# A change to a kernel

A Trainium2 kernel in Tile for eight cores. Each change is traced through the code before it is run; then its result is given, and at the end why.

## The inputs

From the reference program:

~~~python
D_MODEL = 1024
BATCH = 1
SEQ = 512
DEPTH = 1
SB_HEADS = 8
SB_HEAD_DIM = 64
SB_WIDTH = SB_HEADS * SB_HEAD_DIM
SB_BLOCK = 128
POOL_WINDOWS = (2, 4, 8, 16)
POOL_GROUPS = 4
POOL_GROUP_DIM = 64
POOL_WIDTH = POOL_GROUPS * POOL_GROUP_DIM
GM_GROUPS = 4
GM_GROUP_DIM = 64
GM_WIDTH = GM_GROUPS * GM_GROUP_DIM
GM_CHUNK = 128
N_BRANCH = 3
D_FF = 4 * D_MODEL
RMS_EPS = 1e-6
IN_SIZES = (SB_WIDTH, SB_WIDTH, SB_WIDTH, POOL_WIDTH, GM_WIDTH, GM_WIDTH, N_BRANCH * D_MODEL)
D_IN = sum(IN_SIZES)
IN_SPLITS = tuple(int(s) for s in np.cumsum(IN_SIZES)[:-1])
kernel_name = "hybrid_stickbreak_pool_gmlp_block"
_drawn_inputs = setup_float32
def setup_float32(seed: int = 0) -> dict:
    key = jax.random.key(0)
    ks = jax.random.split(key, 18)
    def nrm(k, shape, scale):
        return jax.random.normal(k, shape, jnp.float32) * scale
    def gain(k, shape):
        return 1.0 + 0.05 * jax.random.normal(k, shape, jnp.float32)
    return {
        "x": nrm(ks[0], (BATCH, SEQ, D_MODEL), 1.0),
        "w_in": nrm(ks[1], (DEPTH, D_MODEL, D_IN), D_MODEL ** -0.5),
        "w_pool": nrm(ks[2], (DEPTH, POOL_GROUPS, POOL_GROUP_DIM, POOL_GROUP_DIM), POOL_GROUP_DIM ** -0.5),
        "pool_scale": gain(ks[3], (DEPTH, POOL_WIDTH)),
        "gm_gain": gain(ks[4], (DEPTH, GM_WIDTH)),
        "w_spatial": nrm(ks[5], (DEPTH, GM_GROUPS, GM_CHUNK, GM_CHUNK), GM_CHUNK ** -0.5),
        "b_spatial": gain(ks[6], (DEPTH, GM_GROUPS, GM_CHUNK)),
        "w_br_sb": nrm(ks[7], (DEPTH, SB_WIDTH, D_MODEL), SB_WIDTH ** -0.5),
        "w_br_pool": nrm(ks[8], (DEPTH, POOL_WIDTH, D_MODEL), POOL_WIDTH ** -0.5),
        "w_br_gm": nrm(ks[9], (DEPTH, GM_WIDTH, D_MODEL), GM_WIDTH ** -0.5),
        "w_out": nrm(ks[10], (DEPTH, D_MODEL, D_MODEL), D_MODEL ** -0.5),
        "g_mix_pre": gain(ks[11], (DEPTH, D_MODEL)),
        "g_mix_post": gain(ks[12], (DEPTH, D_MODEL)),
        "g_ff_pre": gain(ks[13], (DEPTH, D_MODEL)),
        "g_ff_post": gain(ks[14], (DEPTH, D_MODEL)),
        "w_ff_in": nrm(ks[15], (DEPTH, D_MODEL, D_FF), D_MODEL ** -0.5),
        "w_ff_out": nrm(ks[16], (DEPTH, D_FF, D_MODEL), D_FF ** -0.5),
    }
def setup_float32(seed=0):
    import zlib
    import numpy as np
    out = dict(_drawn_inputs(seed))
    spreads = {}
    factors = {'gm_gain': 4.758, 'b_spatial': 3.078}
    for name, (base, spread) in spreads.items():
        noise = np.random.default_rng([zlib.crc32(name.encode()), seed]).standard_normal(out[name].shape)
        drawn = base * np.exp(spread * noise) if base else spread * noise
        out[name] = __import__('jax').numpy.asarray(drawn.astype(out[name].dtype))
    for name, factor in factors.items():
        out[name] = (out[name] * factor).astype(out[name].dtype)
    return out
def setup_inputs():
    return {k: jnp.asarray(v).astype(jnp.bfloat16) for k, v in setup_float32(0).items()}
~~~

## The kernel

This version passes the check below.

~~~python
import numpy as np
import ml_dtypes
from concourse import mybir, bass
from concourse import replica_groups as rg
BF = mybir.dt.bfloat16
F32 = mybir.dt.float32
AF = mybir.ActivationFunctionType
OP = mybir.AluOpType
ET = mybir.EngineType
GROUPS = [list(range(8))]
EPS = 1e-6
S8 = ("core_a", "core_b", "hbm")
LNSET = "natural_log_exp_and_others"
GESET = "gelu_apprx_tanh_and_others"
def input_shard_spec():
    return {
        "x": (None, S8, None),
        "w_spatial": (None, None, "hbm", None),
        "b_spatial": (None, None, "hbm"),
        "w_br_sb": (None, None, S8),
        "w_br_pool": (None, None, S8),
        "w_br_gm": (None, None, S8),
        "w_out": (None, S8, None),
        "w_ff_in": (None, None, S8),
        "w_ff_out": (None, S8, None),
    }
def pool_bands():
    b = np.zeros((2, 80, 4, 64), np.float32)
    for v in range(2):
        for g in range(4):
            w = 2 ** (g + 1)
            for t in range(64):
                n = min(t + 1, w) if v == 0 else w
                b[v, t + 17 - w:t + 17, g, t] = 1.0 / n
                b[v, t + 16, g, t] -= 1.0
    return b.astype(ml_dtypes.bfloat16)
def kernel(tc, ins, outs):
    nc = tc.nc
    with tc.sbuf_pool(name="sb", bufs=1) as sb, tc.psum_pool(name="ps", bufs=1) as pp:
        with tc.manual_schedule(engines={ET.PE, ET.Activation, ET.DVE, ET.SP}):
            body(tc, nc, ins, outs[0], sb, pp)
def body(tc, nc, ins, out, sb, pp):
    V, A, G, T, SP = nc.vector, nc.scalar, nc.gpsimd, nc.tensor, nc.sync
    def bank(i, shape, dt=F32):
        return pp.tile(shape, dt, tag=f"b{i}", name=f"b{i}")
    def st(shape, dt, name):
        return sb.tile(shape, dt, name=name)
    def mm(out, lhsT, rhs, start, stop):
        return T.matmul(out, lhsT, rhs, start=start, stop=stop, skip_group_check=True)
    def after(load, dep):
        tc.add_manual_dep(load.ins, dep.ins.name, mybir.DependencyInfo(mybir.DependencyClass.Sync, mybir.DependencyReason.DATA), reason="order")
    def gather(dst, src, pat, stream, **kw):
        with tc.collective(replica_groups=GROUPS, shared_outs=[dst], sems=1, stream=stream) as cc:
            inc = cc.remote_dma_broadcast_einops(dst, src, remote_sem=cc.sems[0], **pat, **kw)
            cc.wait_inc(cc.sems[0], inc, acquire=[dst])
        return cc.last_trigger
    gr1 = st([8, 128], BF, "gr1")
    A.dma_start(out=gr1[:], in_=ins["g_mix_pre"][0].rearrange("(k p) -> k p", p=128))
    A.preload_act_table_set(LNSET)
    xs = st([64, 1024], BF, "xs")
    SP.dma_start(out=xs[:], in_=ins["x"][0])
    wr = ins["w_in"][0].rearrange("(k p) n -> p k n", p=128)
    wqk = st([128, 8, 128], BF, "wqk")
    wv = st([128, 8, 64], BF, "wv")
    wuv = st([128, 8, 512], BF, "wuv")
    SP.dma_start(out=wuv[:, 0:4], in_=wr[:, 0:4, 1792:2304])
    SP.dma_start(out=wuv[:, 4:8], in_=wr[:, 4:8, 1792:2304])
    pid = nc.partition_id()
    SP.dma_start(out=wqk[:, :, 0:64], in_=wr[:, :, bass.ds(pid * 64, 64)])
    SP.dma_start(out=wqk[:, :, 64:128], in_=wr[:, :, bass.ds(pid * 64 + 512, 64)])
    gr = st([20, 128], BF, "gr")
    for i, nm in enumerate(("g_mix_post", "g_ff_pre")):
        SP.dma_start(out=gr[8 * i:8 * i + 8], in_=ins[nm][0].rearrange("(k p) -> k p", p=128))
    for i, nm in enumerate(("pool_scale", "gm_gain")):
        SP.dma_start(out=gr[16 + 2 * i:18 + 2 * i], in_=ins[nm][0].rearrange("(k p) -> k p", p=128))
    wsp = st([64, 4, 128], BF, "wsp")
    bd = st([128, 2, 128], BF, "bd")
    bb = st([128, 2, 64], BF, "bb")
    ident = st([128, 128], BF, "ident")
    dum = st([128, 512], BF, "dum")
    V.memset(dum[:], 0.0)
    pdum = bank(4, [128, 512])
    def dummies(n, b=None):
        p = pdum if b is None else bank(b, [128, 512])
        for i in range(n):
            mm(p[:], dum[:, 0:128], dum[:], True, True)
    G.memset(ident[:], 0.0)
    G.affine_select(out=ident[:], in_=ident[:], compare_op=OP.not_equal, fill=1.0, base=0, pattern=[[-1, 128]], channel_multiplier=1)
    epst = st([128, 1], F32, "epst")
    V.memset(epst[:], 4 * EPS)
    negm = st([128, 128], BF, "negm")
    G.memset(negm[:], 0.0)
    G.affine_select(out=negm[:], in_=negm[:], compare_op=OP.is_gt, fill=-1e30, base=0, pattern=[[1, 128]], channel_multiplier=-1)
    negu = st([128, 128], BF, "negu")
    G.memset(negu[:], -1.0)
    G.affine_select(out=negu[:], in_=negu[:], compare_op=OP.is_ge, fill=0.0, base=0, pattern=[[-1, 128]], channel_multiplier=1)
    causal = st([64, 192], BF, "causal")
    G.memset(causal[:], 1.0)
    G.affine_select(out=causal[:], in_=causal[:], compare_op=OP.is_ge, fill=0.0, base=-64, pattern=[[1, 192]], channel_multiplier=-1)
    nones = st([128, 128], BF, "nones")
    V.memset(nones[:], -1.0)
    ones = st([128, 128], BF, "ones")
    V.memset(ones[:], 1.0)
    hT = st([128, 8, 528], BF, "hT")
    V.memset(hT[:, :, 0:16], 0.0)
    qT = st([128, 512], BF, "qT")
    kT = st([128, 512], BF, "kT")
    vz = st([128, 4, 128], BF, "vz")
    V.memset(qT[64:128], 0.0)
    V.memset(kT[64:128], 0.0)
    V.memset(bd[:], 0.0)
    V.memset(vz[:], 0.0)
    ss2 = st([64, 2], F32, "ss2")
    scr = st([64, 1024], BF, "scr")
    A.activation(scr[:, 0:512], xs[:, 0:512], AF.Square, accum_out=ss2[:, 0:1])
    V.scalar_tensor_tensor(out=scr[:, 512:1024], in0=xs[:, 512:1024], scalar=1.0, in1=xs[:, 512:1024], op0=OP.mult, op1=OP.mult, accum_out=ss2[:, 1:2])
    pg1 = bank(1, [128, 8], BF)
    dummies(3)
    T.transpose(pg1[:], gr1[:], ident[0:8, 0:8])
    g1 = st([128, 8], F32, "g1")
    ssx = st([64, 1], F32, "ssx")
    V.tensor_tensor(ssx[:], ss2[:, 0:1], ss2[:, 1:2], OP.add)
    eps1 = st([64, 1], F32, "eps1")
    V.memset(eps1[:], EPS)
    rsx = st([64, 1], F32, "rsx")
    A.activation(rsx[:], ssx[:], AF.Ln, bias=eps1[:], scale=1.0 / 1024)
    A.activation(rsx[:], rsx[:], AF.Exp, scale=-0.5)
    A.preload_act_table_set(GESET)
    pw = bank(6, [64, 2, 4, 64], BF)
    V.tensor_copy(g1[:], pg1[:])
    dg = st([64, 64], BF, "dg")
    V.tensor_scalar(out=dg[:], in0=ident[0:64, 0:64], scalar1=rsx[:], scalar2=None, op0=OP.mult)
    px = bank(0, [128, 8, 64])
    for k in range(8):
        mm(px[:, k], xs[:, 128 * k:128 * k + 128], dg[:], True, True)
    dummies(1)
    hsr = st([128, 8, 64], BF, "hsr")
    for c in range(2):
        s = slice(4 * c, 4 * c + 4)
        ev1 = V.tensor_tensor(hsr[:, s], px[:, s], g1[:, s].unsqueeze(2).to_broadcast([128, 4, 64]), OP.mult)
        trig = gather(hT[:, s, 16:528], hsr[:, s], dict(repeat="R p k f -> S p k (R f)"), f"h{c}")
    ev = st([128, 2, 8, 256], BF, "ev")
    V.memset(ev[:], 0.0)
    wp = st([128, 8, 256], BF, "wp")
    after(SP.dma_start(out=wv[:], in_=wr[:, :, bass.ds(pid * 64 + 1024, 64)]), ev1)
    SP.dma_start(out=wsp[:], in_=ins["w_spatial"][0].rearrange("g t p -> t g p"))
    SP.dma_start(out=wp[:], in_=wr[:, :, 1536:1792])
    for h in range(2):
        SP.dma_start(out=bb[64 * h:64 * h + 64],
                     in_=ins["b_spatial"][0].rearrange("(t h) s -> h t s", h=2)[h].partition_broadcast(64))
        SP.dma_start(out=bd[64 * h:64 * h + 64, :, 64 * h:64 * h + 64],
                     in_=ins["w_pool"][0].rearrange("(t h) c d -> h c t d", h=2)[h])
    pband = st([80, 4, 64], BF, "pband")
    bands = nc.inline_tensor(pool_bands())
    SP.dma_start(out=pband[:], in_=bands[bass.ds((pid + 7) // 8, 1)].rearrange("v s g t -> s (v g) t"))
    wg = st([128, 3, 8, 128], BF, "wg")
    hp = st([128, 8, 80], BF, "hp")
    with tc.issue_after(trig.ins):
        G.tensor_copy(hp[:, :, 16:80], hsr[:])
    puv = bank(2, [128, 128 + 256])
    pu, pvv = puv[:, 0:128], puv[0:64, 128:384]
    mm(pu[:, 0:64], wuv[:, 0, 0:128], hsr[:, 0], True, False)
    for k in range(8):
        mm(pvv, hsr[:, k], wuv[:, k, 256:512], False, k == 7)
    for k in range(8):
        for t in range(2):
            if k or t:
                mm(pu[:, 64 * t:64 * t + 64], wuv[:, k, 128 * t:128 * t + 128], hsr[:, k], False, k == 7)
    pgv = bank(5, [128, 20], BF)
    T.transpose(pgv[:], gr[:], ident[0:20, 0:20])
    pxo = bank(1, [128, 8, 64], BF)
    for k in range(8):
        T.transpose(pxo[:, k], xs[:, 128 * k:128 * k + 128], ident[0:64, 0:64])
    gu = st([128, 128], F32, "gu")
    gvv = st([64, 256], F32, "gvv")
    A.activation(gvv[:], pvv, AF.Gelu_apprx_tanh)
    A.activation(gu[:], pu, AF.Gelu_apprx_tanh)
    A.preload_act_table_set(LNSET)
    sv = st([64, 1], F32, "sv")
    scv = st([64, 256], F32, "scv")
    V.scalar_tensor_tensor(out=scv[:], in0=gvv[:], scalar=1.0, in1=gvv[:], op0=OP.mult, op1=OP.mult, accum_out=sv[:])
    rsv = st([64, 1], F32, "rsv")
    A.activation(rsv[:], sv[:], AF.Ln, bias=eps1[:], scale=1.0 / 256)
    A.activation(rsv[:], rsv[:], AF.Exp, scale=-0.5)
    pq = [bank(7, [128, 256]), bank(0, [128, 256])]
    for k in range(8):
        for i in (1, 0):
            mm(pq[i][:], wqk[:, k], hT[:, k, 16 + 256 * i:272 + 256 * i], k == 0, k == 7)
    A.activation(qT[0:64, 256:512], pq[1][0:64], AF.Copy, scale=0.125)
    A.activation(kT[0:64, 256:512], pq[1][64:128], AF.Copy)
    V.tensor_copy(kT[0:64, 0:256], pq[0][64:128])
    kev = V.tensor_scalar(out=qT[0:64, 0:256], in0=pq[0][0:64], scalar1=0.125, scalar2=None, op0=OP.mult)
    vn = st([64, 256], BF, "vn")
    vop = V.tensor_scalar(out=vn[:], in0=gvv[:], scalar1=rsv[:], scalar2=None, op0=OP.mult)
    vall = st([64, 8, 256], BF, "vall")
    gather(vall[:], vn[:], dict(repeat="R p f -> S p R f"), "vn")
    vch = st([64, 2, 256], BF, "vch")
    after(SP.dma_start(out=wg[:, 2], in_=wr[:, :, bass.ds(pid * 128 + 2304 + 2048, 128)]), vop)
    gvec = st([128, 20], F32, "gvec")
    V.tensor_copy(gvec[:], pgv[:])
    gpost, g2, psc, gmgain = gvec[:, 0:8], gvec[:, 8:16], gvec[:, 16:18], gvec[:, 18:20]
    xo = st([128, 8, 64], BF, "xo")
    V.tensor_copy(xo[:], pxo[:])
    gpg2 = st([128, 8], F32, "gpg2")
    V.tensor_tensor(gpg2[:], gpost, g2, OP.mult)
    xg2 = st([128, 8, 64], F32, "xg2")
    G.tensor_tensor(xg2[:], xo[:], g2.unsqueeze(2).to_broadcast([128, 8, 64]), OP.mult)
    G.tensor_copy(vch[:], vall[:, bass.ds((pid // 2) * 2, 2)])
    G.tensor_copy(hp[:, :, 0:16], hT[:, :, bass.ds(pid * 64, 16)])
    units = {0: [(2, 256, 512, 0), (3, 384, 512, 256)],
             1: [(1, 256, 512, 0), (0, 256, 512, 256)],
             2: [(0, 0, 256, 0), (1, 128, 256, 256)]}
    width = {0: 384, 1: 512, 2: 384}
    z = {}
    E = st([128, 3, 512], F32, "E")
    L = st([128, 3, 512], BF, "L")
    at = st([128, 3, 512], BF, "at")
    for b in range(3):
        z[b] = bank(3 + b, [128, width[b]])
        first = True
        for (j, t0, t1, o) in units[b]:
            mm(z[b][:, o:o + t1 - t0], kT[:, 128 * j:128 * j + 128], qT[:, t0:t1], first, False)
            first = False
            if t0 <= 128 * j < t1:
                oo = o + 128 * j - t0
                mm(z[b][:, oo:oo + 128], ident[:], negm[:], False, False)
    def softplus(b):
        w = width[b]
        A.activation(E[:, b, 0:w], z[b][:], AF.Exp)
        A.activation(E[:, b, 0:w], E[:, b, 0:w], AF.Ln, bias=1.0)
        return V.scalar_tensor_tensor(out=L[:, b, 0:w], in0=E[:, b, 0:w], scalar=44.0, in1=z[b][:], op0=OP.min, op1=OP.max)
    def prob(b):
        A.activation(at[:, b, 0:width[b]], z[b][:], AF.Exp)
    wvp = bank(1, [128, 4, 64])
    for n in range(4):
        for k in range(8):
            mm(wvp[:, n], hT[:, k, 16 + 128 * n:144 + 128 * n], wv[:, k], n == 0 and k == 0, k == 7)
    wst = st([64, 2, 4, 64], BF, "wst")
    for m in range(2):
        for g in range(4):
            T.transpose(pw[:, m, g], wsp[:, g, 64 * m:64 * m + 64], ident[0:64, 0:64])
    l0 = softplus(0)
    for m in range(2):
        V.tensor_tensor(wst[:, m], pw[:, m], causal[:, bass.ds((pid % 2) * 64 + 64 - 64 * m, 64)].unsqueeze(1).to_broadcast([64, 4, 64]), OP.mult)
    after(SP.dma_start(out=wg[:, 0], in_=wr[:, :, bass.ds(pid * 128 + 2304, 128)]), kev)
    SP.dma_start(out=wg[:, 1], in_=wr[:, :, bass.ds(pid * 128 + 2304 + 1024, 128)])
    mm(z[0][:, 256:384], negu[:], L[:, 0, 256:384], False, True)
    mm(z[0][:, 128:256], nones[:], L[:, 0, 256:384], False, False)
    mm(z[0][:, 0:256], negu[:], L[:, 0, 0:256], False, True)
    l1 = softplus(1)
    V.tensor_copy(vz[:, :, 0:64], wvp[:])
    prob(0)
    pmx = bank(2, [128, 2, 64])
    for g in range(4):
        q = slice(64 * (g % 2), 64 * (g % 2) + 64)
        for m in range(2):
            mm(pmx[q, g // 2], vch[:, m, 64 * g:64 * g + 64], wst[:, m, g], g < 2 and m == 0, m == 1)
    ppl = bank(0, [80, 256])
    def pproj(k0, k1):
        for k in range(k0, k1):
            mm(ppl[:], hp[:, k], wp[:, k], k == 0, k == 7)
    pproj(0, 5)
    for (o, own) in ((0, False), (256, True)):
        mm(z[1][:, o + 128:o + 256], nones[:], L[:, 0, 256:384], False, False)
        mm(z[1][:, o:o + 256], nones[:], L[:, 0, 0:256], False, False)
        if own:
            mm(z[1][:, o:o + 256], nones[:], L[:, 1, 0:256], False, False)
        mm(z[1][:, o:o + 256], negu[:], L[:, 1, o:o + 256], False, True)
    pproj(5, 8)
    l2 = softplus(2)
    prob(1)
    gm_ = st([128, 2, 64], F32, "gm_")
    gmt = st([128, 2, 64], BF, "gmt")
    V.tensor_tensor(gm_[:], pmx[:], gmgain.unsqueeze(2).to_broadcast([128, 2, 64]), OP.mult)
    V.tensor_tensor(gm_[:], gm_[:], bb[:], OP.add)
    V.tensor_tensor(gmt[:].rearrange("p t f -> p (t f)"), gm_[:].rearrange("p t f -> p (t f)"), gu[:], OP.mult)
    opg = st([128, 4, 512], BF, "opg")
    gather(opg[:, 2:4], gmt[:], dict(repeat="R p t f -> S p t (R f)"), "gm")
    P = st([80, 256], BF, "P")
    pmb = st([128, 2, 64], BF, "pmb")
    mm(z[2][:, 256:384], negu[:], L[:, 2, 256:384], False, True)
    mm(z[2][:, 128:256], nones[:], L[:, 2, 256:384], False, False)
    mm(z[2][:, 0:256], negu[:], L[:, 2, 0:256], False, True)
    prob(2)
    A.preload_act_table_set(GESET)
    def halves(ap):
        return ap.rearrange("p k (r h f) -> p k h r f", h=2, f=32)
    hTv = halves(hT[:, :, 16:528])
    th = st([128, 2, 3, 256], BF, "th")
    sg = st([128, 3, 256], F32, "sg")
    mg = st([128, 2, 3, 256], BF, "mg")
    mT = st([128, 2, 256], BF, "mT")
    pg, br = {}, {}
    def gate(hf, b, bk, ks=(0, 8)):
        if ks[0] == 0:
            pg[hf, b] = bank(bk, [128, 8, 32])
        for k in range(*ks):
            mm(pg[hf, b][:], wg[:, b, k], hTv[:, k, hf], k == 0, k == 7)
        if ks[1] == 8:
            p = pg[hf, b][:].rearrange("p r f -> p (r f)")
            if hf == 0:
                A.activation(th[:, hf, b], p, AF.Tanh, scale=0.5)
            else:
                A.activation(sg[:, b], p, AF.Exp, scale=-1.0)
    def sigmoid(b, part=None):
        if part != 1:
            A.activation(sg[:, b], sg[:, b], AF.Ln, bias=1.0)
        if part != 0:
            A.activation(th[:, 1, b], sg[:, b], AF.Exp, scale=-1.0)
    po = bank(1, [128, 512])
    oT = st([64, 512], BF, "oT")
    osb = st([128, 4, 512], BF, "osb")
    pat_o = dict(repeat="R (p c) f -> S (R p) c f", sizes={"c": 4})
    mm(po[:, 256:512], vz[:, 2], at[:, 0, 0:256], True, False)
    mm(po[:, 384:512], vz[:, 3], at[:, 0, 256:384], False, False)
    mm(po[:, 256:512], vz[:, 1], at[:, 1, 0:256], False, False)
    mm(po[:, 256:512], vz[:, 0], at[:, 1, 256:512], False, True)
    oev0 = V.tensor_copy(oT[:, 256:512], po[0:64, 256:512])
    V.tensor_copy(P[:], ppl[:])
    gather(osb[:, :, 256:512], oT[:, 256:512], pat_o, "oa")
    gate(0, 2, 6, (0, 4))
    mm(po[:, 0:256], vz[:, 0], at[:, 2, 0:256], False, False)
    mm(po[:, 128:256], vz[:, 1], at[:, 2, 256:384], False, True)
    oev = V.tensor_copy(oT[:, 0:256], po[0:64, 0:256])
    gather(osb[:, :, 0:256], oT[:, 0:256], pat_o, "ob")
    pwin = bank(2, [128, 2, 64])
    for g in range(4):
        mm(pwin[64 * (g % 2):64 * (g % 2) + 64, g // 2], P[:, 64 * g:64 * g + 64], pband[:, g], g < 2, True)
    V.tensor_copy(pmb[:], pwin[:])
    gate(0, 2, 6, (4, 8))
    pl = bank(2, [128, 2, 64])
    for t in range(2):
        mm(pl[:, t], bd[:, t], pmb[:, t], t == 0, True)
    plm = st([128, 2, 64], BF, "plm")
    ple = V.tensor_tensor(plm[:], pl[:], psc.unsqueeze(2).to_broadcast([128, 2, 64]), OP.mult)
    gather(opg[:, 0:2], plm[:], dict(repeat="R p t f -> S p t (R f)"), "pl")
    wbs = st([128, 4, 128], BF, "wbs")
    wbp = st([128, 4, 128], BF, "wbp")
    wo = st([128, 1024], BF, "wo")
    gfb = st([128, 256], BF, "gfb")
    SP.dma_start(out=wbp[:, 2:4], in_=ins["w_br_gm"][0].rearrange("(t p) n -> p t n", p=128))
    after(SP.dma_start(out=wbs[:], in_=ins["w_br_sb"][0].rearrange("(P c) n -> P c n", c=4)), oev0)
    after(SP.dma_start(out=wbp[:, 0:2], in_=ins["w_br_pool"][0].rearrange("(t p) n -> p t n", p=128)), oev)
    SP.dma_start(out=wo[:], in_=ins["w_out"][0])
    gfsrc = ins["g_ff_post"][0].rearrange("(q c) -> q c", q=4)
    SP.dma_start(out=gfb[:], in_=gfsrc.partition_broadcast(32))
    w1 = st([128, 8, 512], BF, "w1")
    w2 = st([128, 4, 1024], BF, "w2")
    w1r = ins["w_ff_in"][0].rearrange("(k p) n -> p k n", p=128)
    w2r = ins["w_ff_out"][0].rearrange("(m p) n -> p m n", p=128)
    def load_w1(ks, dep):
        for k in ks:
            ld = SP.dma_start(out=w1[:, 2 * k:2 * k + 2], in_=w1r[:, 2 * k:2 * k + 2])
            if k == ks[0]:
                after(ld, dep)
    def load_w2(ks, dep=None):
        for k in ks:
            ld = SP.dma_start(out=w2[:, k], in_=w2r[:, k])
            if dep is not None and k == ks[0]:
                after(ld, dep)
    load_w1((0, 1), ple)
    quad = st([128, 128], F32, "quad")
    qtab = nc.inline_tensor(np.kron(np.eye(32), np.ones((4, 4))).astype(np.float32))
    SP.dma_start(out=quad[:], in_=qtab[:])
    osv, opv = halves(osb[:]), halves(opg[:])
    def branch(hf, b, bk):
        br[hf, b] = bank(bk, [128, 8, 32])
        nk = 4 if b == 0 else 2
        for k in range(nk):
            lhs = wbs[:, k] if b == 0 else wbp[:, 2 * (b - 1) + k]
            rhs = osv[:, k, hf] if b == 0 else opv[:, 2 * (b - 1) + k, hf]
            mm(br[hf, b][:], lhs, rhs, k == 0, k == nk - 1)
    def gating(hf, b):
        V.scalar_tensor_tensor(out=mg[:, hf, b], in0=th[:, hf, b], scalar=1.0 if hf == 0 else 2.0, in1=br[hf, b][:].rearrange("p r f -> p (r f)"),
                               op0=OP.add if hf == 0 else OP.mult, op1=OP.mult)
    def merge(hf):
        gating(hf, 2)
        gating(hf, 0)
        V.tensor_tensor(mg[:, hf, 2], mg[:, hf, 2], mg[:, hf, 0], OP.add)
        gating(hf, 1)
        V.tensor_tensor(mT[:, hf], mg[:, hf, 1], mg[:, hf, 2], OP.add)
    yo = st([128, 2, 8, 256], BF, "yo")
    ry = st([128, 2, 8, 8, 32], BF, "ry")
    a2a = dict(rearrange="R p n (S f) -> S p R n f")
    sq = st([128, 2, 8, 32], BF, "sq")
    yg = st([128, 2, 8, 32], F32, "yg")
    ygg = st([128, 2, 8, 32], F32, "ygg")
    rs = st([128, 2, 32], F32, "rs")
    hs = st([128, 2, 8, 32], BF, "hs")
    h2 = st([128, 2, 8, 256], BF, "h2")
    py, pss = {}, {}
    def yproj(hf, banks):
        for i in range(4):
            pn = bank(banks[i], [128, 2, 256])
            for n in (2 * i, 2 * i + 1):
                mm(pn[:, n % 2], wo[:, 128 * n:128 * n + 128], mT[:, hf], n % 2 == 0, True)
            ns = slice(2 * i, 2 * i + 2)
            if i % 2 == 0:
                A.activation(yo[:, hf, ns], pn[:], AF.Copy)
            else:
                e = V.tensor_copy(yo[:, hf, ns], pn[:])
            gather(ry[:, hf, :, ns], yo[:, hf, ns], a2a, f"y{hf}{i}")
        return e
    def ysum(hf, i, bk, cs=(0, 1)):
        if cs[0] == 0:
            py[hf, i] = bank(bk, [128, 4, 32])
        for c in cs:
            for r in range(8):
                mm(py[hf, i][:, 2 * c:2 * c + 2], ident[:], ry[:, hf, r, 4 * i + 2 * c:4 * i + 2 * c + 2], c == 0 and r == 0, r == 7)
        if cs[-1] == 0:
            return
        h = slice(4 * i, 4 * i + 4)
        A.activation(sq[:, hf, h], py[hf, i][:], AF.Square)
        V.tensor_tensor(ygg[:, hf, h], py[hf, i][:], gpg2[:, h].unsqueeze(2).to_broadcast([128, 4, 32]), OP.mult)
    def ystat(hf, bk):
        pss[hf] = bank(bk, [128, 32])
        for n in range(8):
            mm(pss[hf][:], ones[:], sq[:, hf, n], n == 0, n == 7)
        A.activation(rs[:, hf], pss[hf][:], AF.Ln, bias=epst[:], scale=1.0 / 1024)
        A.activation(rs[:, hf], rs[:, hf], AF.Exp, scale=-0.5)
    def hidden(hf):
        f = slice(32 * hf, 32 * hf + 32)
        rsb = rs[:, hf].unsqueeze(1).to_broadcast([128, 4, 32])
        hh = [slice(0, 4), slice(4, 8)]
        for s in hh:
            V.tensor_tensor(ygg[:, hf, s], ygg[:, hf, s], rsb, OP.mult)
        for c, s in enumerate(hh):
            V.tensor_tensor(hs[:, hf, s], ygg[:, hf, s], xg2[:, s, f], OP.add)
            gather(h2[:, hf, s], hs[:, hf, s], dict(repeat="R p k f -> S p k (R f)"), f"d{hf}{c}")
    x2 = st([128, 2, 2, 32, 4], BF, "x2")
    x2n = st([128, 2, 256], BF, "x2n")
    s2 = st([128, 2], F32, "s2")
    ev2 = st([128, 2], F32, "ev2")
    v2 = st([128, 2], F32, "v2")
    scr2 = st([128, 256], F32, "scr2")
    def residual(hf):
        f = slice(32 * hf, 32 * hf + 32)
        rsb = rs[:, hf].unsqueeze(1).to_broadcast([128, 8, 32])
        for i in range(2):
            h = slice(4 * i, 4 * i + 4)
            V.tensor_tensor(yg[:, hf, h], py[hf, i][:], gpost[:, h].unsqueeze(2).to_broadcast([128, 4, 32]), OP.mult)
        V.tensor_tensor(yg[:, hf], yg[:, hf], rsb, OP.mult)
        V.tensor_tensor(x2[:, hf].rearrange("p j f q -> p q j f"), yg[:, hf].rearrange("p (q j) f -> p q j f", j=2), xo[:, :, f].rearrange("p (q j) f -> p q j f", j=2), OP.add)
    def xnat(hf, bk):
        px2 = bank(bk, [128, 2, 128], BF)
        for j in range(2):
            T.transpose(px2[:, j], x2[:, hf, j].rearrange("p f q -> p (f q)"), ident[:])
        V.tensor_copy(x2n[:, hf], px2[:].rearrange("p j f -> p (j f)"))
    hid = st([128, 2, 4, 256], BF, "hid")
    rl = st([128, 2, 4, 256], BF, "rl")
    ph = {}
    def ff1(hf, b, hooks=()):
        ph[hf] = [bank(i, [128, 2, 256]) for i in b]
        order = [(k, m) for k in range(4) for m in range(4)] + [(k, m) for mp in range(2) for k in range(4, 8) for m in (2 * mp, 2 * mp + 1)]
        hooks = dict(hooks)
        for i, (k, m) in enumerate(order):
            mm(ph[hf][m // 2][:, m % 2], w1[:, k, 128 * m:128 * m + 128], h2[:, hf, k], k == 0 and m % 2 == 0, k == 7)
            if i + 1 in hooks:
                hooks[i + 1]()
    def relu(hf, i):
        A.activation(rl[:, hf, 2 * i:2 * i + 2], ph[hf][i][:], AF.Relu)
        V.tensor_tensor(hid[:, hf, 2 * i:2 * i + 2], rl[:, hf, 2 * i:2 * i + 2], rl[:, hf, 2 * i:2 * i + 2], OP.mult)
    gate(0, 0, 7)
    branch(0, 2, 3)
    gate(0, 1, 0)
    A.preload_act_table_set(LNSET)
    branch(0, 0, 4)
    branch(0, 1, 5)
    merge(0)
    gate(1, 2, 1, (0, 6))
    dep = yproj(0, (2, 6, 7, 0))
    load_w1((2, 3), dep)
    load_w2((0, 1))
    gate(1, 2, 1, (6, 8))
    sigmoid(2)
    gate(1, 0, 3)
    ysum(0, 0, 4, (0,))
    gate(1, 1, 5, (0, 2))
    ysum(0, 0, 4, (1,))
    gate(1, 1, 5, (2, 4))
    sigmoid(0)
    ysum(0, 1, 2)
    gate(1, 1, 5, (4, 8))
    ystat(0, 0)
    sigmoid(1)
    branch(1, 2, 1)
    branch(1, 0, 7)
    branch(1, 1, 6)
    dummies(4, 0)
    gating(1, 2)
    hidden(0)
    gating(1, 0)
    G.tensor_tensor(mg[:, 1, 2], mg[:, 1, 2], mg[:, 1, 0], OP.add)
    gating(1, 1)
    V.tensor_tensor(mT[:, 1], mg[:, 1, 1], mg[:, 1, 2], OP.add)
    dep = yproj(1, (3, 5, 0, 1))
    load_w2((2, 3), dep)
    residual(0)
    def hook1():
        ysum(1, 0, 3)
        ysum(1, 1, 5)
    ff1(0, (7, 6), ((20, hook1), (24, lambda: relu(0, 0)), (26, lambda: ystat(1, 0))))
    hidden(1)
    relu(0, 1)
    yp0 = st([128, 2, 8, 32, 4], BF, "yp0")
    yp1 = st([128, 2, 2, 8, 16, 4], BF, "yp1")
    rec0 = st([128, 2, 8, 128], BF, "rec0")
    rec1 = st([128, 2, 2, 8, 64], BF, "rec1")
    pf = {}
    sf = st([128, 2, 2], F32, "sf")
    fg = st([128, 2, 2, 128], F32, "fg")
    ff = st([128, 2], F32, "ff")
    e2e = dict(rearrange="R p (S x) -> S p R x")
    def collect(hf, sl):
        own, others = ev[sl, hf, 0], ev[sl, hf, 1:8]
        with tc.collective(replica_groups=GROUPS, shared_outs=[others], sems=1, stream=f"f{hf}{sl.start}") as cc:
            for arm in tc.SwitchCoreId([ET.Pool]):
                rank = arm.logical % 8
                node = arm.node_id_4
                def phys(r):
                    return rg.logical_to_physical_core_id(arm.logical - rank + r, node)
                if rank:
                    peer = rg.CoreAddress.from_physical(phys(0))
                    cc.remote_dma(ev[sl, hf, rank], own, remote_sem=cc.sems[0], pid=peer.pnc, routing_id=peer.rid,
                                  dma_engine_mask=rg.get_dma_mask_from_physical(arm.pa.phys, phys(0)))
                else:
                    cc.wait_entry_barrier(synchronizes=[others])
                    total = sum(rg.get_dma_mask_from_physical(phys(r), arm.pa.phys).bit_count() for r in range(1, 8))
                    cc.wait_inc(cc.sems[0], total, acquire=[others])
    ov = out[0].rearrange("(r h s) (q j) -> h (s q) r j", r=8, h=2, q=4)
    ALL = slice(0, 128)
    def evac(eng, dst, pn, f):
        o, i = dst.rearrange("p s f q -> p q s f"), pn[:].rearrange("p q (s f) -> p q s f", f=f)
        if eng is V:
            return V.tensor_copy(o, i)
        else:
            return A.activation(o, i, AF.Copy)
    def ff2a(j, banks, engs):
        pn = [bank(b, [128, 2, 256]) for b in banks]
        order = [(qp, m) for mp in range(2) for qp in range(2) for m in (2 * mp, 2 * mp + 1)] if j == 0 else [(qp, m) for qp in range(2) for m in range(4)]
        for qp, m in order:
            for q in range(2):
                n = 4 * qp + 2 * q + j
                mm(pn[qp][:, q], w2[:, m, 128 * n:128 * n + 128], hid[:, 0, m], m == 0 and q == 0, m == 3)
            if m == 3:
                evac(engs[qp], yp0[:, j, :, :, 2 * qp:2 * qp + 2], pn[qp], 32)
        gather(rec0[:, j], yp0[:, j].rearrange("p s f q -> p (s f q)"), e2e, f"e{j}")
    def ff2b(c, j, banks, engs):
        w = 4 // len(banks)
        for b in range(len(banks)):
            pn = bank(banks[b], [128, w, 128])
            for m in range(4):
                for q in range(w):
                    n = 2 * (b * w + q) + j
                    mm(pn[:, q], w2[:, m, 128 * n:128 * n + 128], hid[:, 1, m].rearrange("p (r f) -> p r f", f=32)[:, :, 16 * c:16 * c + 16],
                       m == 0 and q == 0, m == 3)
            e = evac(engs[b], yp1[:, c, j, :, :, b * w:b * w + w], pn, 16)
        gather(rec1[:, c, j], yp1[:, c, j].rearrange("p s f q -> p (s f q)"), e2e, f"e{c}{j}")
        return e
    def ffsum(key, j, bk, sl, src):
        pf[key, j] = bank(bk, [128, 128])
        for r in range(8):
            mm(pf[key, j][sl], src[:, r], ident[:], r == 0, r == 7)
        hf = key[0]
        A.activation(scr2[sl, 0:128], pf[key, j][sl], AF.Square, accum_out=sf[sl, hf, j:j + 1])
        V.tensor_tensor(fg[sl, hf, j], pf[key, j][sl], gfb[sl, 128 * j:128 * j + 128], OP.mult)
    def final(hf, sl, engs, last):
        psf = bank(7, [128, 1])
        for j in range(2):
            mm(psf[sl], quad[sl, sl], sf[sl, hf, j:j + 1], j == 0, j == 1)
        A.activation(ff[sl, hf:hf + 1], psf[sl], AF.Ln, bias=ev2[sl, hf:hf + 1], scale=1.0 / 1024)
        A.activation(ff[sl, hf:hf + 1], ff[sl, hf:hf + 1], AF.Exp, scale=-0.5)
        V.scalar_tensor_tensor(out=ev[sl, hf, 0], in0=fg[sl, hf].rearrange("p j i -> p (j i)"), scalar=ff[sl, hf:hf + 1], in1=x2n[sl, hf], op0=OP.mult, op1=OP.add)
        collect(hf, sl)
        n = 8 // len(engs)
        for i, eng in enumerate(engs):
            ld = eng.dma_start(out=ov[hf, sl, n * i:n * i + n], in_=ev[sl, hf, n * i:n * i + n])
            after(ld, last)
    ff2a(0, (1, 2), (A, V))
    xnat(0, 4)
    residual(1)
    ff1(1, (7, 0), ((24, lambda: relu(1, 0)),))
    relu(1, 1)
    xnat(1, 4)
    for hf in range(2):
        A.activation(scr2[:], x2n[:, hf], AF.Square, accum_out=s2[:, hf:hf + 1])
    ff2a(1, (6, 1), (V, A))
    ps2 = bank(4, [128, 2])
    mm(ps2[:], quad[:], s2[:], True, True)
    V.tensor_scalar(out=v2[:], in0=ps2[:], scalar1=1.0 / 1024, scalar2=EPS, op0=OP.mult, op1=OP.add)
    V.scalar_tensor_tensor(out=ev2[:], in0=v2[:], scalar=EPS, in1=v2[:], op0=OP.mult, op1=OP.mult)
    C0, C1 = slice(0, 64), slice(64, 128)
    ff2b(0, 0, (3,), (V,))
    ffsum((0,), 0, 2, ALL, rec0[:, 0])
    ff2b(0, 1, (5,), (A,))
    ffsum((0,), 1, 6, ALL, rec0[:, 1])
    ff2b(1, 0, (0,), (V,))
    last = ff2b(1, 1, (1, 3), (A, V))
    ffsum((1, 0), 0, 4, C0, rec1[:, 0, 0])
    final(0, ALL, (SP,), last)
    ffsum((1, 0), 1, 4, C0, rec1[:, 0, 1])
    final(1, C0, (SP,), last)
    ffsum((1, 1), 0, 2, C1, rec1[:, 1, 0])
    ffsum((1, 1), 1, 5, C1, rec1[:, 1, 1])
    final(1, C1, (SP, A), last)
~~~

## The check

Each version is built for the chip and then run in the instruction-level simulator with its race detector on. The run must end, and the outputs must be finite and agree with the reference within bounds. A version can fail by a data race, a semaphore race, a deadlock, NaN or inf, wrong values, a read of memory that it has not written, or a refusal by the build. The simulator fills memory that was never written with NaN and refuses most reads of bytes that still belong to an earlier tile. Tile gives a tile its slot at its first write; tiles of one tag take their slots in the order in which the code first writes them, while other ready work may be reordered; a deadlock over slots is found when the kernel is built.

## Change 1, to the kernel above

~~~diff
--- before.py
+++ after.py
@@ -462,9 +462,10 @@
         V.tensor_tensor(hid[:, hf, 2 * i:2 * i + 2], rl[:, hf, 2 * i:2 * i + 2], rl[:, hf, 2 * i:2 * i + 2], OP.mult)
     gate(0, 0, 7)
     branch(0, 2, 3)
-    gate(0, 1, 0)
+    gate(0, 1, 0, (0, 4))
+    branch(0, 0, 4)
+    gate(0, 1, 0, (4, 8))
     A.preload_act_table_set(LNSET)
-    branch(0, 0, 4)
     branch(0, 1, 5)
     merge(0)
     gate(1, 2, 1, (0, 6))
@@ -473,33 +474,33 @@
     load_w2((0, 1))
     gate(1, 2, 1, (6, 8))
     sigmoid(2)
-    gate(1, 0, 3)
+    gate(1, 0, 3, (0, 6))
     ysum(0, 0, 4, (0,))
-    gate(1, 1, 5, (0, 2))
+    gate(1, 0, 3, (6, 8))
     ysum(0, 0, 4, (1,))
-    gate(1, 1, 5, (2, 4))
+    branch(1, 2, 1)
+    ysum(0, 1, 2)
     sigmoid(0)
-    ysum(0, 1, 2)
-    gate(1, 1, 5, (4, 8))
+    branch(1, 0, 7)
+    gating(1, 2)
     ystat(0, 0)
-    sigmoid(1)
-    branch(1, 2, 1)
-    branch(1, 0, 7)
-    branch(1, 1, 6)
-    dummies(4, 0)
-    gating(1, 2)
-    hidden(0)
+    gate(1, 1, 5)
     gating(1, 0)
     G.tensor_tensor(mg[:, 1, 2], mg[:, 1, 2], mg[:, 1, 0], OP.add)
+    hidden(0)
+    branch(1, 1, 6)
+    dummies(3, 0)
+    sigmoid(1)
     gating(1, 1)
     V.tensor_tensor(mT[:, 1], mg[:, 1, 1], mg[:, 1, 2], OP.add)
-    dep = yproj(1, (3, 5, 0, 1))
-    load_w2((2, 3), dep)
-    residual(0)
+    def hook0():
+        dep = yproj(1, (3, 5, 1, 6))
+        load_w2((2, 3), dep)
+        residual(0)
     def hook1():
         ysum(1, 0, 3)
         ysum(1, 1, 5)
-    ff1(0, (7, 6), ((20, hook1), (24, lambda: relu(0, 0)), (26, lambda: ystat(1, 0))))
+    ff1(0, (7, 0), ((8, hook0), (20, hook1), (24, lambda: relu(0, 0)), (26, lambda: ystat(1, 1))))
     hidden(1)
     relu(0, 1)
     yp0 = st([128, 2, 8, 32, 4], BF, "yp0")
@@ -577,11 +578,11 @@
             ld = eng.dma_start(out=ov[hf, sl, n * i:n * i + n], in_=ev[sl, hf, n * i:n * i + n])
             after(ld, last)
     ff2a(0, (1, 2), (A, V))
-    xnat(0, 4)
+    xnat(0, 6)
     residual(1)
     ff1(1, (7, 0), ((24, lambda: relu(1, 0)),))
     relu(1, 1)
-    xnat(1, 4)
+    xnat(1, 6)
     for hf in range(2):
         A.activation(scr2[:], x2n[:, hf], AF.Square, accum_out=s2[:, hf:hf + 1])
     ff2a(1, (6, 1), (V, A))
@@ -596,10 +597,10 @@
     ffsum((0,), 1, 6, ALL, rec0[:, 1])
     ff2b(1, 0, (0,), (V,))
     last = ff2b(1, 1, (1, 3), (A, V))
+    final(0, ALL, (SP,), last)
     ffsum((1, 0), 0, 4, C0, rec1[:, 0, 0])
-    final(0, ALL, (SP,), last)
-    ffsum((1, 0), 1, 4, C0, rec1[:, 0, 1])
+    ffsum((1, 0), 1, 6, C0, rec1[:, 0, 1])
+    ffsum((1, 1), 0, 2, C1, rec1[:, 1, 0])
     final(1, C0, (SP,), last)
-    ffsum((1, 1), 0, 2, C1, rec1[:, 1, 0])
     ffsum((1, 1), 1, 5, C1, rec1[:, 1, 1])
     final(1, C1, (SP, A), last)
~~~

### Trace

1. Hunks in order.
- Hunk 1: `gate(0, 1, 0)` is split into k 0–3 and k 4–7 (b0), with `branch(0, 0, 4)` (b4) between them, ahead of the `LNSET` preload.
- Hunk 2: reorders the hf=1 gates, branches, gatings, sigmoids, `ysum(0,…)`, `ystat(0, 0)` and `hidden(0)`; `dummies(3, 0)`. `yproj(1)` now uses b3, b5, b1, b6 and moves, with `load_w2((2, 3))` and `residual(0)`, into a hook after matmul 8 of `ff1(0)`. `ff1(0)` uses b7, b0; `ystat(1)` uses b1.
- Hunk 3: both `xnat` calls go from b4 to b6.
- Hunk 4: `final(0)` moves before `ffsum((1, 0), 0, 4)`; `ffsum((1, 0), 1)` uses b6; `ffsum((1, 1), 0, 2)` moves before `final(1, C0)`.

2. Rule for the walk. Each tag `b{i}` has one slot, and PE, ACT, DVE and SP run under `manual_schedule`. A new tile needs every reader of the previous tile of its tag done. The question per bank: does a reader stand, on its own queue, behind something that needs the new tile? Pool carries the gather triggers and is not in the manual set.

3. Hunk 1. `pg[0,1]` is created when `ks[0] == 0` and reused for (4, 8); start is `k == 0` only. The interleaved start lands in b4, and the Trainium skill (PSUM — Partial Sum Buffer) states that a first matmul clears bits only in its own bank, so b0's partial sum survives. The previous b4 tile `z[1]` was last read by `prob(1)`, far earlier. The Tanh is issued inside `gate(0,1,0,(4,8))`, still before the `LNSET` preload. `merge(0)` follows all three branches and all three Tanh writes of `th[:,0]`.

4. SBUF producers and consumers in hunk 2's new order.
- `gating(1,2)` needs `th[:,1,2]` (`sigmoid(2)`, earlier) and `br[1,2]` (`branch(1,2,1)`, earlier).
- `sigmoid(0)` needs `sg[:,0]`, written in `gate(1,0,3,(6,8))` two calls after the first part; it precedes.
- `gating(1,0)` needs `sigmoid(0)` and `branch(1,0,7)`, both before.
- `sigmoid(1)` needs `sg[:,1]` from `gate(1,1,5)`, now whole, before it; `gating(1,1)` follows `sigmoid(1)` and `branch(1,1,6)`.
- `ystat(0,0)` reads `sq[:,0,0:8]`: n 0–3 from `ysum(0,0,4,(1,))`, n 4–7 from `ysum(0,1,2)`.
- `hidden(0)` reads `rs[:,0]` and `ygg[:,0]`, written by those same calls.
- The `mT[:,1]` add follows the Pool add and `gating(1,1)`.
Every read has its writer above it.

5. Banks up to `ff1(0)`.
- b1: `pg[1,2]` is read by the Exp in `gate(1,2,1,(6,8))`; then `br[1,2]`, read by `gating(1,2)`.
- b3: `br[0,2]` (merge), then `pg[1,0]`, open across `ysum(0,0,4,(0,))` in b4 only.
- b4: `br[0,0]` (merge), then `py[0,0]`; start is `c == 0 and r == 0`, and c=1 writes columns 64–127 onto cleared bits. No other start hits b4 between.
- b2: yproj(0) i=0 tile, read by its ACT copy, then `py[0,1]`.
- b7: yproj i=2 tile, then `br[1,0]`, read by `gating(1,0)`.
- b0: yproj i=3 tile, `pss[0]` (read by Ln), then the dummy tile, which has no reader.
- b5: `br[0,1]`, then `pg[1,1]`. b6: yproj i=1 tile, then `br[1,1]`.
Each reader is issued before the next tile's first write.

6. `ff1(0, (7, 0))`. Both tiles are created up front. Trips 1–4 are (0,0), (0,1), (0,2), (0,3): m=0 starts b7, m=2 starts b0. Trip 8 is (1,3), then `hook0`. Are b7 or b0 touched while open? `yproj(1)` writes b3, b5, b1, b6: previous readers are the `pg[1,0]` Exp, the `pg[1,1]` Exp, `gating(1,2)` and `gating(1,1)`, all issued before `ff1`. No overlap with b7 or b0. The old list's b0 is the one replaced by b6.

7. Could PE stall inside `hook0`? It needs `mT[:,1]` from DVE, whose chain includes `sigmoid(1)` and `branch(1,1,6)`, both earlier on their queues, and the Pool add, earlier in code. Trips 1–8 need `h2[:,0,0:2]` from gather `d00` and `w1[:,0:2]` from `load_w1((0,1))`. Trip 17 onward needs `w1[:,4:8]` from `load_w1((2,3), dep)` of `yproj(0)`, unchanged. `residual(0)` reads `py[0,0]` (b4), `py[0,1]` (b2), `rs[:,0]`; neither bank gets a new tile before `ff2a(0,(1,2))`, which follows in code.

8. Remaining hooks. At 20 (k=5, m=1 done), `hook1` opens `py[1,0]` in b3 and `py[1,1]` in b5; the earlier tiles there are read by the yproj copies i=0 (ACT) and i=1 (DVE) of `hook0`. `ry[:,1]` comes from gathers `y10`–`y13`, issued in `hook0`. At 24, trips 17–24 have finished m=0,1 through k=7, so `relu(0,0)` reads a complete b7. At 26, `pss[1]` takes b1 after the i=2 ACT copy, which sits ahead of `hook1`'s Squares. `relu(0,1)` reads b0 after trip 32.

9. Collective order. Before: d00, d01, y10–y13, d10, d11. After: `hidden(0)` still precedes `yproj(1)`, so the sequence is identical. The Pool add now precedes the `d0` triggers in code and depends only on `gating(1,2)` and `gating(1,0)`, which stand ahead of `hidden(0)` on DVE; no cycle forms. SP: `load_w2((2,3), dep)` waits on the i=3 DVE copy, and `w2[:,2:4]` is first read in `ff2a(0)`, later in code.

10. Hunk 3. `ff2a(0,(1,2))`: b1 follows the Ln on `pss[1]`, b2 follows `residual(0)`. `xnat(0,6)` follows the DVE copy of yproj(1) i=3; it reads `x2[:,0]` from `residual(0)`. `ff1(1,(7,0))` follows `relu(0,0)` and `relu(0,1)`. `xnat(1,6)` follows the first `xnat` copy and reads `x2[:,1]` from `residual(1)`. `ff2a(1,(6,1))` takes b6 after that copy, which is earlier on DVE than its own `evac`. `ps2` takes b4 after `residual(0)`. The bf16 tile is 512 bytes per partition, inside a bank.

11. Hunk 4. `final(0)` reads `sf[:,0,0:2]`, `fg[:,0]`, `ev2`, `x2n[:,0]`, all written above, and `last` is defined one line earlier. b4: `ps2` was read by `v2`. b6: `pf[(0,),1]` was read inside its own `ffsum`, so `pf[(1,0),1]` can follow. Previously b4 served twice; now the banks differ. b2: `pf[(0,),0]` was consumed before `ffsum((1,1),0,2)`. That call writes `sf[C1,1,0]`, `fg[C1,1,0]` and `scr2[C1]`; `final(1,C0)` reads only partitions 0–63, including `quad[C0,C0]`. `final(1,C1)` still follows both C1 sums; b5 follows the `ff2b(0,1)` evac. b7 passes from `ph[1][0]` through three `psf` tiles, each read by its Ln first. Gathers e10 and e11 still precede collect f00, f10, f164 in code.

12. Weighing. No reader was found behind the first write of its slot's successor, no start lands in a bank with an open group, and the collective sequence is unchanged. The riskiest new access is `yproj(1)` running inside the open `ff1(0)` groups; `yproj(1, (3, 5, 1, 6))` against `ff1(0, (7, 0))` closes it, with `gating(1, 1)` freeing b6 beforehand. A residual risk is a semaphore race in the collectives under shifted timing, which the printed lines do not show. The forecast is a pass.

Verdict before the run: it passes the check (chance of passing: 85 in 100).

### Result

The version passed the check.

## Why change 1 passed

A near version deadlocked:

~~~text
concourse.bass_interp.DeadlockException: Deadlock detected!
Tile b4_714 (needed by I-717, InstMatmult from kernel.py::49) is waiting for a slot of tag 'b4' (without tag= or offset=, a tile's tag is its name) of pool 'ps' (bufs=1); all of that tag's slots are held by b4_613.
If the tiles on a line above must be live at the same time, raise bufs= for their tag or give some of them another tag.
Core 0, ins I-718, InstMatmult from kernel.py::49 deadlocked waiting for instruction I-717, InstMatmult from kernel.py::49 to start in instruction I-718
[cut]
~~~

From that version to this one:

~~~diff
--- before.py
+++ after.py
@@ -495,5 +495,5 @@
     V.tensor_tensor(mT[:, 1], mg[:, 1, 1], mg[:, 1, 2], OP.add)
     def hook0():
-        dep = yproj(1, (3, 5, 0, 1))
+        dep = yproj(1, (3, 5, 1, 6))
         load_w2((2, 3), dep)
         residual(0)
@@ -501,5 +501,5 @@
         ysum(1, 0, 3)
         ysum(1, 1, 5)
-    ff1(0, (7, 4), ((8, hook0), (20, hook1), (24, lambda: relu(0, 0)), (26, lambda: ystat(1, 0))))
+    ff1(0, (7, 0), ((8, hook0), (20, hook1), (24, lambda: relu(0, 0)), (26, lambda: ystat(1, 1))))
     hidden(1)
     relu(0, 1)
~~~

The tightest place is the pair of banks that `ff1(0, …)` opens before `hook0`. The change moves `residual(0)` into that hook, behind `yproj(1, …)`, so `py[0, 0]` (b4) and `py[0, 1]` (b2) stay live through the first 8 matmuls of `ff1`. The rule comes from the code and the message: each tag has one slot (`bufs=1`), and PE and DVE keep their issue order under `manual_schedule`.

The near version had `ff1(0, (7, 4), …)`. Its third matmul, (k, m) = (0, 2), first writes the b4 tile and needs `py[0, 0]` released. The last reader of that tile is `residual(0)` on DVE, behind the `yproj(1)` copies. Those need `yproj(1)` matmuls, which stand on PE after matmul 8. The message shows this cycle: `b4_714`, needed by I-717, waits for the slot held by `b4_613`, which is `py[0, 0]`, the b4 tile that the code writes last before `ff1(0, (7, 4), …)`, and I-718 waits behind I-717.

`ff1(0, (7, 0), …)` breaks it. b7's last reader is `gating(1, 0)` and b0 last held the unread tile of `dummies(3, 0)`, both issued before `ff1`. Since b0 then stays open until `relu(0, 1)`, `yproj(1, (3, 5, 1, 6))` and `ystat(1, 1)` keep off it; leaving them on b0 would close a like cycle (not run). The pass is a simulator result only.

The trace in hindsight. Step 7 decided it: `residual(0)` still reads b4 and b2, and neither bank gets a new tile before `ff2a(0, (1, 2))`. Steps 5, 6 and 8 closed b7, b0 and the hook banks; trips 8, 20 and 24 recount to (1,3), (5,1) and (7,1). Step 12 ranked `yproj(1)` inside the open groups as the riskiest access, while the near version failed on b4 held for the moved `residual(0)`. Step 2's claim that Pool carries the gather triggers, used again in step 9, is inferred rather than printed. The result settles step 12's doubt about a semaphore race for this simulator run, not for the chip.

To carry over. When a PSUM reader is moved into a hook inside a matmul loop under a fixed engine order with one slot per tag, list the banks that reader still holds and check that no matmul issued before the hook opens a tile of those tags. Check also that calls inside the hooks avoid the banks the loop keeps open.
